# A change to a kernel

A Trainium2 kernel in Tile. Each change is traced through the code before it is run; then its result is given, and at the end why.

## The inputs

From the reference program:

~~~python
D_MODEL = 1024
BATCH = 1
SEQ = 512
DEPTH = 2
GRID_W = 64
CTX_LEN = 256
EPS = 1e-6
N_MIXERS = 4
D_MIX = D_MODEL
D_GROUP = D_MIX // N_MIXERS
A_HEADS = 4
A_DH = D_GROUP // A_HEADS
B_HEADS = 4
B_DH = D_GROUP // B_HEADS
WIN_H = 8
WIN_W = 16
C_HEADS = 4
C_DV = D_GROUP // C_HEADS
C_DK = C_DV // 2
C_GATE_RANK = 16
C_GATE_NORM = 16.0
D_HEADS = 4
D_NOPE = D_GROUP // D_HEADS
D_V = D_GROUP // D_HEADS
D_ROPE = D_NOPE // 2
ROPE_FREQS = D_ROPE // 4
ROPE_BASE = 10000.0
D_Q_RANK = 3 * D_GROUP // 4
D_KV_RANK = D_GROUP // 2
MLA_SCALE = (D_NOPE + D_ROPE) ** -0.5
Q_BLOCK = 128
CHUNK = 64
N_GROUPS = 4
EXPERTS_PER_GROUP = 8
N_EXPERTS = N_GROUPS * EXPERTS_PER_GROUP
TOP_K = 2
D_EXPERT = D_MODEL // 4
MOE_BLOCK = 256
IN_SIZES = (
    D_GROUP, D_GROUP, D_GROUP, D_GROUP, D_GROUP,
    D_GROUP, D_GROUP, D_GROUP,
    C_HEADS * C_DK, C_HEADS * C_DK, C_HEADS * C_DV, C_HEADS * C_DV,
    C_GATE_RANK, C_GATE_RANK,
    D_Q_RANK, D_KV_RANK, D_ROPE,
)
~~~

The reference program's inputs, by name, type and shape:

~~~text
x: float32 [1, 512, 1024]
c: float32 [1, 1024]
ctx: float32 [1, 256, 1024]
c_ctx: float32 [1024]
w_mod: float32 [2, 1024, 6144]
b_mod: float32 [2, 6144]
norm1_g: float32 [2, 1024]
norm2_g: float32 [2, 1024]
w_in: float32 [2, 1024, 3200]
w_out: float32 [2, 1024, 1024]
hgrn_lb_logits: float32 [2, 2, 256]
hgrn_norm_g: float32 [2, 256]
na_rpb: float32 [2, 4, 15, 31]
gla_wg_f: float32 [2, 16, 128]
gla_bg_f: float32 [2, 128]
gla_wg_b: float32 [2, 16, 128]
gla_bg_b: float32 [2, 128]
gla_norm_g: float32 [2, 256]
mla_q_norm_g: float32 [2, 192]
mla_w_uq: float32 [2, 192, 384]
mla_kv_norm_g: float32 [2, 128]
mla_w_ukv: float32 [2, 128, 512]
moe_w_rg: float32 [2, 1024, 4]
moe_b_rg: float32 [2, 4]
moe_w_re: float32 [2, 1024, 32]
moe_b_re: float32 [2, 32]
moe_w_gu: float32 [2, 32, 1024, 512]
moe_w_dn: float32 [2, 32, 256, 1024]
final_norm_g: float32 [1024]
~~~

## The kernel

This version passes the check below. Parts that the changes do not touch are left out, as marked.

~~~python
import math
from contextlib import ExitStack
import numpy as np
import concourse.bass as bass
import concourse.tile as tile
from concourse import mybir
from concourse._compat import with_exitstack
F32 = mybir.dt.float32
F32R = mybir.dt.float32r
BF16 = mybir.dt.bfloat16
I32 = mybir.dt.int32
AF = mybir.ActivationFunctionType
ALU = mybir.AluOpType
AX = mybir.AxisListType
P = 128
D = 1024
KT = 8
NT = 6
T = 768
CTXN = 256
DEPTH = 2
EPS = 1e-6
NEXP = 32
OOB = 1 << 20
C_H, C_NA, C_G, C_M = 0, 1280, 2048, 2848
# ... lines 26 to 32 stand in the diff
    cst = {}
    j = np.arange(P)[:, None]
    i = np.arange(P)[None, :]
    ident = (j == i).astype(f)
# ... lines 37 to 40 left out
    cst["masks"] = np.concatenate([ident, m_up, m_lo, half, ustrict], axis=1)
# ... lines 42 to 45 left out
    C = np.zeros((32, 512), f)
    S = np.zeros((32, 512), f)
    for d in range(32):
        a, part, q = d // 16, (d % 16) // 8, d % 8
        C[d] = co[:, a, q]
        S[d] = si[:, a, q] * (f(-1) if part == 0 else f(1))
    cst["rope"] = np.stack([C, S], axis=0)
    win = np.full((P, 4, 3, 16), -1e30, f)
    for tq in range(4):
        for m3 in range(3):
# ... lines 56 to 59 left out
            cs = np.clip(cq - 8, 0, 48)
# ... lines 61 to 71 left out
def hybrid_kernel(ctx: ExitStack, tc: tile.TileContext, a: dict, out: bass.AP, dbg=None, stop=None):
    nc = tc.nc
    V, S, G, TE = nc.vector, nc.scalar, nc.gpsimd, nc.tensor
    def dump(name, ap, dst=None):
        if dbg is not None and name in dbg:
# ... lines 77 to 82 left out
    class Pools(ExitStack):
        def pool(self, name, side="left", bufs=1):
            return self.enter_context(tc.tile_pool(name=name, bufs=bufs, side=side, reuse_waits="tile"))
        def close(self):
            if self in stacks:
                stacks.remove(self)
            if rings and rings[-1][0] is self:
                rings.pop()
            super().close()
    def pools():
        p = Pools()
        stacks.append(p)
# ... lines 95 to 98 left out
        for st_ in reversed(list(stacks)):
            st_.close()
        return True
    base = ctx.enter_context(ExitStack())
# ... lines 103 to 113 stand in the diff
            cur["pools"].close()
        cur["name"], cur["pools"] = name, pools()
# ... lines 116 to 139 stand in the diff
    def open_ring(n):
        p_ = pools()
        rings.append((p_, p_.pool("ring", side="right"), n))
        return p_
    def ring(shape, dtype=F32):
        _, p_, n_ = rings[-1]
        return p_.tile(shape, dtype, name="w", tag="w", bufs=n_)
# ... lines 147 to 152 left out
    ident, m_up, m_lo, halves, ustr = (masks[:, n, :] for n in range(5))
# ... lines 154 to 168 left out
    G.iota(iota_i, pattern=[[1, 64]], base=0, channel_multiplier=0)
# ... lines 170 to 172 left out
    G.iota(row1_i, pattern=[[2 * P, NT], [1, 2]], base=1, channel_multiplier=2)
# ... lines 174 to 195 left out
    pt = ppt()
# ... lines 197 to 203 left out
    V.tensor_tensor(lbt, lbt, bc(lbm, 0, 2), op=ALU.subtract)
# ... lines 205 to 207 left out
    V.tensor_tensor(lbt, lbt, bc(lbm, 0, 2), op=ALU.mult)
# ... lines 209 to 218 left out
    V.tensor_tensor(llb, llb, lz, op=ALU.add)
    llb_d = cp.tile([P, 4], F32, name="llb_d")
    V.tensor_tensor(llb_d, llb[:, 1], llb[:, 0], op=ALU.subtract)
    def mm(o, lhsT, rhs, start, stop, **kw):
        TE.matmul(o, lhsT, rhs, start=start, stop=stop, **kw)
    def rstd_of(dst, ss, n):
        S.activation(dst, ss, AF.Ln, bias=eps[0:dst.shape[0]], scale=1.0 / n)
        S.activation(dst, dst, AF.Exp, scale=-0.5)
    def rstd_col(ss, n):
        G.tensor_scalar(ss, ss, 1.0 / n, EPS, op0=ALU.mult, op1=ALU.add)
        G.tensor_tensor(ss, ss, mhalf, op=ALU.pow)
    def col_load(dst, vec, n, eng=None):
        with nc.allow_non_contiguous_dma(reason="small"):
            (eng or nc.sync).dma_start(dst, vec.rearrange("(k p) -> p k", k=n))
    def row_bcast(dst, vec):
        n = vec.shape[-1]
# ... lines 235 to 238 left out
    for t_ in bmt:
        V.memset(t_, 0.0)
    def modulation(L, gs):
        for g in gs:
            cs = slice(g * 512, (g + 1) * 512)
# ... lines 244 to 250 stand in the diff
                    nc.sync.dma_start(wt, a["w_mod"][L, k * P:(k + 4) * P, cs].rearrange("(k p) c -> p k c", p=P))
                for j in range(4):
                    mm(pm[32 * j:32 * j + 32, 0:P], cT[:, k, :], wt[:, k % 4, j * P:(j + 1) * P], k == 0, k == KT - 1)
# ... lines 254 to 262 stand in the diff
                for w in range(2):
                    V.scalar_tensor_tensor(ABs[L][:, w, 1], ABs[L][:, w, 1], 1.0, g1, op0=ALU.add, op1=ALU.mult)
            if g in (8, 9):
# ... lines 266 to 270 left out
                V.scalar_tensor_tensor(mr, mr, 1.0, g2, op0=ALU.add, op1=ALU.mult)
            if g >= 4:
                for w in range(2):
                    nc.sync.dma_start(MOD[L][w, cs].rearrange("(j c) -> j c", j=4),
                                      mr.rearrange("(j r) c -> j r c", r=32)[:, w, :])
            yield
    def mod_bcast(wk, L, v, w, tag):
        t = wk.tile([P, D], F32, name=tag, tag=tag, bufs=1)
        row_bcast(t, MOD[L][w, v * D:(v + 1) * D])
        return t
    def layer(L):
        last = L == DEPTH - 1
        qt0 = 2 if last else 0
        N = NT - qt0
# ... lines 285 to 295 left out
        class Env:
            safe = False
            def __init__(self, ni, ns):
                self.ni, self.ns = ni, ns
            def i(self, shape=(P, T), dtype=F32):
                return self.wi.tile(list(shape), dtype, name="i", tag="i", bufs=self.ni)
            def s(self, shape=(P, T), dtype=F32):
                return self.ws.tile(list(shape), dtype, name="s", tag="s", bufs=self.ns)
            def small(self, shape, nm, bufs=2, dtype=F32):
                return (self.ws or self.wi).tile(list(shape), dtype, name=nm, tag=nm, bufs=bufs)
        class Units(Env):
            nm = "u"
            def i(self, shape=(P, T), dtype=F32):
                return self.wi.tile(list(shape), dtype, name=self.nm, tag="u", bufs=self.ni)
            s = i
# ... lines 311 to 314 left out
        def weave(*gens):
            st_ = [[g_, 0, n_] for g_, n_ in gens]
            while st_:
                s_ = min(st_, key=lambda e_: e_[1] / e_[2])
                try:
                    next(s_[0])
                    s_[1] += 1
                except StopIteration:
                    st_.remove(s_)
        def take(g_, n_):
            for _ in range(n_):
                try:
                    next(g_)
                except StopIteration:
                    return
                yield
        def chain(*gens):
            for g_ in gens:
                yield from g_
        def norm1(E, halloc, from_y):
            n1 = pools()
            wk = n1.pool("n1p")
            AB = ABs[L]
# ... lines 338 to 354 left out
            for w in (1, 0):
                t0, cnt = TOKS[w]
                ts_ = slice(t0, t0 + cnt)
                for k in range(KT):
                    pt = ppt()
                    for n in range(cnt // P):
                        TE.transpose(pt[:, n * P:(n + 1) * P], xn[t0 // P + n][:, k * P:(k + 1) * P], ident)
                    sc, bi = AB[:, w, 1, k:k + 1], AB[:, w, 0, k:k + 1]
# ... lines 363 to 387 left out
        def fm(E, wt, c0, M, evac, groups=(0, 1)):
# ... lines 389 to 417 left out
        def safe_att(E, hpp, dk, q, k, d, cc, qsc, gsc, att):
            for li, s in enumerate((64, 32, 16, 8, 4, 2, 1, 0)):
# ... lines 420 to 435 left out
                for h in range(hpp):
                    sl = slice(h * dk, h * dk + dk)
                    for n in qtiles:
                        pa = pmm()
                        ts_ = slice(n * P, (n + 1) * P)
# ... lines 441 to 444 left out
        def recurrence(E, npt, hpp, dk, q_of, kg_of, v_of, qsc, gsc, blk, levels, gate_of, gcol, orow, safe, flag):
# ... lines 446 to 448 left out
            def prepare(q2, d):
# ... lines 450 to 458 left out
                dec = E.small([P, NT], "dec", 3)
                if shared:
                    mid = v3(cc, P)[:, :, P // 2 - 1 if d == 0 else P // 2]
                    un = E.small([P, NT], "un")
                    V.tensor_tensor(un, end, mid, op=ALU.subtract)
                    if d == 0:
                        V.tensor_tensor(dec[:, 0:5], un[:, 0:5], mid[:, 1:6], op=ALU.add)
                    else:
                        V.tensor_tensor(dec[:, 3:6], un[:, 2:5], mid[:, 3:6], op=ALU.add)
                        V.tensor_tensor(dec[:, 0:1], un[:, 5:6], mid[:, 0:1], op=ALU.add)
                        V.tensor_tensor(dec[:, 1:2], un[:, 0:1], mid[:, 1:2], op=ALU.add)
                    for sl in ((slice(0, 5),) if d == 0 else (slice(0, 2), slice(3, 6))):
                        S.activation(dec[:, sl], dec[:, sl], AF.Exp, scale=gsc)
                else:
                    e0, e1 = E.s(), E.s()
                    dd = e1 if d == 0 else e0
                    V.tensor_tensor(v3(dd, P), at_of(c, P, P - 1), v3(cc, P), op=ALU.subtract)
                    S.activation(e0, c if d == 0 else dd, AF.Exp, scale=gsc)
# ... lines 477 to 483 stand in the diff
                    if safe:
                        for t_ in atts[q2]:
                            V.memset(t_, 0.0)
                if safe:
                    safe_att(E, hpp, dk, q, k, d, cc, qsc, gsc, atts[q2])
                else:
# ... lines 490 to 492 left out
                    if shared:
                        e1, e0 = kb
                q0s[q2, d] = e0
                sts[q2, d] = (e1, dec)
            def states(q2, d):
                e1, dec = sts[q2, d]
                order = [0, 1, 2, 3, 4, 5] if d == 0 else [1, 0, 5, 4, 3, 2]
                kT = E.s((P, NT, P))
                for n0, n1 in tgroups(0, 4):
                    pt = ppt()
                    for n in range(n0, n1):
                        TE.transpose(pt[:, (n - n0) * P:(n - n0 + 1) * P], e1[:, n * P:(n + 1) * P], ident)
# ... lines 505 to 512 left out
                for a_, n in enumerate(order[:-1]):
                    nx = order[a_ + 1]
# ... lines 515 to 533 left out
            def outputs(q2):
                for f in range(W // P):
                    gate = gate_of(q2 * (W // P) + f)
                    full = None
                    for n0, n1 in tgroups(qt0, 4):
                        m = n1 - n0
                        po = ppt()
                        for n in range(n0, n1):
# ... lines 542 to 546 left out
                            for d in range(2):
                                if (d == 0 and n == 0) or (d == 1 and n == 1):
                                    continue
                                for hh in range(2):
                                    h = 2 * f + hh
                                    sl = slice(h * dk, h * dk + dk)
# ... lines 553 to 559 left out
                        ts_ = slice(n0 * P, n1 * P)
# ... lines 561 to 575 left out
        def within(E, hpp, dk, q, k, d, cc, qsc, gsc, att, blk, levels, flag, kb):
# ... lines 577 to 579 left out
            for li, s in enumerate(levels):
                half = [slice(0, s), slice(s, 2 * s)]
# ... lines 582 to 584 left out
                for dst, sg, hs, c_, src in ((lk, ksg, kp, 1.0, k), (lq, -ksg, qp, qsc, q)):
                    o_ = v3(dst[:, li], s)
                    V.tensor_tensor(o_, v3(cc, 2 * s)[:, :, hs], ref, op=ALU.subtract)
                    S.activation(o_, o_, AF.Exp, scale=sg)
                    V.scalar_tensor_tensor(o_, o_, c_, v3(src, 2 * s)[:, :, hs], op0=ALU.mult, op1=ALU.mult)
            yield
            bk, bq = E.s(), E.s()
            V.tensor_tensor(v3(bq, blk), v3(cc, blk), at_of(cc, blk, blk // 2 - 1 if d == 0 else blk // 2), op=ALU.subtract)
            ends = bass.AP(tensor=bq.tensor, offset=bq.offset, ap=[list(bq.ap[0]), [blk, T // blk], [blk - 1, 2]])
            V.tensor_reduce(flag, ends, axis=AX.XY, op=ALU.max, apply_absolute_value=True)
            if gsc != 1.0:
                G.tensor_scalar(flag, flag, gsc, None, op0=ALU.mult)
# ... lines 597 to 603 stand in the diff
            for h in range(hpp):
                sl = slice(h * dk, h * dk + dk)
                for n0, n1 in tgroups(qt0, 4):
                    pa = pmm().rearrange("p (a b) -> p a b", b=P)
                    for n in range(n0, n1):
                        t0 = n * P
                        u = n - n0
                        mm(pa[:, u, :], bk[sl, t0:t0 + P], bq[sl, t0:t0 + P], True, True, skip_group_check=True)
                        for li, s in enumerate(levels):
                            for b0 in range(0, P, 2 * s):
                                bs = slice((t0 + b0) // 2, (t0 + b0) // 2 + s)
                                lo, hi = slice(b0, b0 + s), slice(b0 + s, b0 + 2 * s)
                                jj, ii = (lo, hi) if d == 0 else (hi, lo)
                                mm(pa[jj, u, ii], lk[sl, li, bs], lq[sl, li, bs], True, True, skip_group_check=True)
# ... lines 618 to 620 left out
                    else:
                        tb = E.s((P, 4, P))
                        V.tensor_tensor(tb[:, 0:m], pa[:, 0:m], bc(m_lo, 0, m), op=ALU.mult)
                        G.tensor_tensor(att[h][:, n0:n1], att[h][:, n0:n1], tb[:, 0:m], op=ALU.add)
                    yield
        lo0 = qt0 * P
        def silus(E, c0, pieces, spill=None):
            u = [E.i(), E.i()]
            pieces.extend(u)
            wt = wchunk(E, [(c0, 256)])
            for q2 in range(2):
                if last:
                    V.memset(u[q2][:, 0:lo0], 0.0)
                t_ = E.i()
                def ev(p, t0, cnt, w, q2=q2, t_=t_):
                    S.copy(u[q2][:, t0:t0 + cnt], p)
                    V.tensor_scalar_max(t_[:, t0:t0 + cnt], p, -87.0)
                yield from fm(E, wt, q2 * P, P, ev, qgroups)
                ts_ = slice(lo0, T)
                S.activation(t_[:, ts_], t_[:, ts_], AF.Exp, scale=-1.0)
                S.activation(t_[:, ts_], t_[:, ts_], AF.Ln, bias=1.0)
                S.activation(t_[:, ts_], t_[:, ts_], AF.Exp, scale=-1.0)
                G.tensor_tensor(u[q2][:, ts_], u[q2][:, ts_], t_[:, ts_], op=ALU.mult)
                if spill is not None:
                    nc.sync.dma_start(GD[spill + q2][:, lo0:T], u[q2][:, lo0:T])
                yield
# ... lines 647 to 723 left out
        def na_project(E, nq, nk, nv):
            wt = wchunk(E, [(C_NA + 512, 256)])
            nv.extend(v_tiles(E))
            def ev(p, n):
                if n < 2:
                    V.tensor_copy(nv[n], p)
                else:
                    t_ = E.small([P, 256], "nvt", 2)
# ... lines 732 to 734 left out
            for m in range(4):
                src = NVD.rearrange("(r m c) d -> m r c d", m=4, c=16)[m]
                nc.sync.dma_start(nv[2 + m], src)
            wt = wchunk(E, [(C_NA, 256)])
            nq.extend((E.i(), E.i()))
            for q2 in range(2):
                yield from fm(E, wt, q2 * P, P, lambda p, t0, cnt, w, q2=q2: S.activation(
                    perm(nq[q2][:, t0:t0 + cnt], w), nat(p, w), AF.Copy, scale=0.125), qgroups)
            wt = wchunk(E, [(C_NA + 256, 256)])
            nk.extend((E.i(), E.i()))
            for q2 in range(2):
                yield from fm(E, wt, q2 * P, P,
# ... lines 747 to 760 stand in the diff
                if i < len(steps):
                    yield from first(*steps[i])
                if i:
                    yield from second(*steps[i - 1])
        def weighted(E, sums, vs, PT, dst, src=lambda p_: p_):
            V.reciprocal(sums, sums)
            r64 = E.small([P, 2, 64], "r64", 2)
            V.tensor_copy(r64, sums.unsqueeze(2).to_broadcast([P, 2, 64]))
            po = ppo()
            for hh in range(2):
# ... lines 771 to 780 stand in the diff
            nc.sync.dma_start(win, a["k_win"].rearrange("p (a b c) -> p a b c", a=4, b=3))
            rp = a["na_rpb_pad"][L]
            for r in range(8):
# ... lines 784 to 786 left out
            for h in range(4):
                if h % 2 == 0:
                    btu = E.i((P, 2, 8, 48))
                bt = btu[:, h % 2]
                src = bass.AP(tensor=SHR.tensor, offset=SHR.offset + h * 960 + 7 * 64 + 15, ap=[[RW2, P], [64, 8], [1, 48]])
# ... lines 792 to 823 stand in the diff
                todo[hp, tq] = (mx, sbs, nkey, keys)
                yield
            def values(hp, tq):
# ... lines 827 to 835 stand in the diff
                    weighted(E, mx[:, 2:4], vs, PT, fulls[hp][:, (tq + 2) * P:(tq + 3) * P])
                else:
                    weighted(E, mx[:, 2:4], vs, PT, lperm(fulls[hp], tq), lambda p_: p_.rearrange("p (r c) -> p r c", c=16))
                if tq == 3:
                    odone(E, 2 + hp, fulls[hp])
                yield
            todo = {}
            yield from ahead([(hp, tq) for hp in range(2) for tq in range(0 if last else -2, 4)], scores, values)
        def mla_project(E, cs):
            c0, c1 = E.i(), E.i()
            wt = wchunk(E, [(C_M, 128), (C_M + 192, 128)])
            yield from fm(E, wt, 0, P, lambda p, t0, cnt, w: S.copy(c0[:, t0:t0 + cnt], p), qgroups)
            yield from fm(E, wt, P, P, lambda p, t0, cnt, w: S.copy(c1[:, t0:t0 + cnt], p))
            cs.extend((c0, c1))
        def c2_project(E, c2):
            wt = wchunk(E, [(C_M + 128, 64), (C_M + 320, 32), (C_G + 768, 32)])
            yield from fm(E, wt, 0, P, lambda p, t0, cnt, w: S.copy(c2[:, t0:t0 + cnt], p))
        def mla_norms(E, cs, c2, r):
            c0, c1 = cs
            rope = [E.s((P, 512)) for _ in range(2)]
# ... lines 856 to 899 left out
        def mla_qkv(E, hu, cs, c2, w_, r):
# ... lines 901 to 909 left out
            qs, ks = ([hu() for _ in range(4)] for _ in range(2))
# ... lines 911 to 915 left out
            sl = slice(64, 96)
# ... lines 917 to 921 left out
            mv = [E.s((P, 3, 256)) for _ in range(2)]
            mv = [mv[n // 3][:, n % 3, :] for n in range(NT)]
# ... lines 924 to 928 left out
            for t_ in (2, 0, 1):
                if t_ == 2:
                    qr = E.s()
                for w in (0, 1):
                    t0, cnt = TOKS[w]
                    ts_ = slice(t0, t0 + cnt)
                    if w in qgroups:
# ... lines 936 to 938 left out
                        if t_ == 2 and w == 0:
                            rt = E.s((P, 512))
                            S.copy(rt, pm)
                            rotate(qr[:, ts_], rt, slice(0, P))
                        elif t_ == 2:
                            S.copy(qr[:, ts_], pm[:, 0:cnt])
                        else:
                            for hh in range(2):
                                S.copy(qs[2 * t_ + hh][pln[hh], ts_], pm[pln[hh], 0:cnt])
                    if t_ < 2:
                        pm = ppj()
                        mm(pm[:, 0:cnt], wk_[:, t_, :], c1[:, ts_], True, True)
                        for hh in range(2):
                            S.copy(ks[2 * t_ + hh][pln[hh], ts_], pm[pln[hh], 0:cnt])
                    yield
                if t_ == 2:
                    for h in range(4):
                        nc.sync.dma_start(qs[h][rot[h % 2], lo0:T], qr[32 * h:32 * h + 32, lo0:T])
            r.extend((qs, ks, mv))
        def mla(E, r):
            qs, ks, mv = r
            fulls, todo = {}, {}
# ... lines 961 to 977 stand in the diff
                todo[hp, n] = (mx, sbs, nkey)
                yield
            def values(hp, n):
# ... lines 981 to 991 stand in the diff
                yield
            yield from ahead([(hp, n) for hp in range(2) for n in qtiles], scores, values)
        if L:
# ... lines 995 to 1000 left out
        def hsplit(k):
            return tuple(hp_.tile([P, T], F32R, name="h", tag="h", bufs=2 * KT) for _ in range(2))
        def hu(shape=(P, T)):
            return hp_.tile(list(shape), F32, name="h", tag="h", bufs=2 * KT)
        E = Units(NU, 0)
# ... lines 1006 to 1008 left out
        def odone(E_, c, full):
            if 2 <= c < 6 and not E_.safe:
# ... lines 1011 to 1018 left out
        def restore(E_):
            for c in range(2, 6):
                u = E_.s()
                nc.sync.dma_start(u[:, lo0:T], OD[c - 2][:, lo0:T])
                osave(c, u)
# ... lines 1024 to 1029 stand in the diff
        drain(c2_project(E, c2), gla_project(E, gqk, gv))
        weave((gla(E, gqk, gv, c2, False), 38),
              (chain(silus(E, C_G + 512, gg, 2), na_project(E, nq, nk, nv), hgrn_z(E, zz, 0)), 24))
        phase("N")
        weave((na(E, nq, nk, nv), 60),
# ... lines 1035 to 1041 stand in the diff
        Em = Units(*(((8, 0), (13, 0))[L]))
        Em.wi = Em.ws = um.pool("um", side="right")
        Em.small, Em.nm = E.small, "um"
        def mods():
            if L == 0:
# ... lines 1047 to 1053 stand in the diff
        phase("P")
        fm_ = rp_.tile([P, 1], F32, name="fmax", tag="fmax", bufs=1)
        V.tensor_reduce(fm_, flags, axis=AX.X, op=ALU.max)
        pt = ppt()
        TE.transpose(pt[0:1, 0:P], fm_, ident)
        fx = rp_.tile([1, 1], F32, name="fx", tag="fx", bufs=1)
        V.tensor_reduce(fx, pt[0:1, 0:P], axis=AX.X, op=ALU.max)
# ... lines 1061 to 1064 left out
        with tc.If(strong > RANGE_MAX):
            E2 = Env(14, 18)
            E2.safe = True
            for part in range(2):
# ... lines 1069 to 1071 left out
                E2.wi, E2.ws = u4.pool("u4"), None
                q_s, gate_s, z_s, v_s = ([] for _ in range(4))
                g_s = []
                if part == 0:
                    drain(silus(E2, C_H, q_s), silus(E2, C_H + 1024, gate_s, 0), hgrn_z(E2, z_s, 0), hgrn_z(E2, z_s, 1),
                          hgrn_v(E2, v_s))
                else:
                    c2_s = E2.i()
                    drain(silus(E2, C_G + 512, gate_s, 2), gla_project(E2, q_s, v_s), c2_project(E2, c2_s))
# ... lines 1081 to 1099 left out
        def wslot():
            i = pieces[0] % NW
            pieces[0] += 1
            for p_, n_ in slots:
                if i < n_:
                    return wpools[p_].tile([P, 2048], F32, name=f"w{p_}", tag=f"w{p_}", bufs=n_)
# ... lines 1106 to 1126 left out
        wk = ph.pool("outp")
        ws = range(1 if last else 2)
# ... lines 1129 to 1141 left out
        for gi, tiles in enumerate(tgroups_):
            for c in range(4):
                cs = slice(c * 256, (c + 1) * 256)
# ... lines 1145 to 1174 left out
            for n in tiles:
# ... lines 1176 to 1186 left out
                for g in range(2):
                    pt = ppt()
# ... lines 1189 to 1203 left out
        wk = pr.pool("rout", side="right")
# ... lines 1205 to 1208 left out
        V.tensor_reduce(m1, gl, axis=AX.X, op=ALU.max)
        eq = sm([4], "eq4")
        i4 = bc(iota[:, 0:4], 0, N)
        V.tensor_tensor(eq, gl, m1.to_broadcast([P, N, 4]), op=ALU.is_equal)
        V.scalar_tensor_tensor(eq, eq, -64.0, i4, op0=ALU.mult, op1=ALU.add)
        gs = sm([1], "gs")
        V.tensor_reduce(gs, eq, axis=AX.X, op=ALU.min)
        V.tensor_scalar(gs, gs, 64.0, None, op0=ALU.add)
        ohg = sm([4], "ohg")
        V.tensor_tensor(ohg, i4, gs.to_broadcast([P, N, 4]), op=ALU.is_equal)
        ex = sm([4], "ex4")
        V.tensor_tensor(ex, gl, m1.to_broadcast([P, N, 4]), op=ALU.subtract)
        S.activation(ex, ex, AF.Exp)
        pg = sm([1], "pg")
        V.tensor_reduce(pg, ex, axis=AX.X, op=ALU.add)
# ... lines 1224 to 1229 left out
        V.tensor_reduce(m1, e8, axis=AX.X, op=ALU.max)
        V.tensor_tensor(e8, e8, m1.to_broadcast([P, N, 8]), op=ALU.subtract)
        S.activation(e8, e8, AF.Exp)
        V.tensor_reduce(m1, e8, axis=AX.X, op=ALU.add)
        V.reciprocal(m1, m1)
        V.tensor_tensor(e8, e8, m1.to_broadcast([P, N, 8]), op=ALU.mult)
# ... lines 1236 to 1239 left out
        for r in range(2):
            mw = sm([1], f"w{r}")
# ... lines 1242 to 1256 left out
        V.tensor_tensor(wsum, wv_[0], wv_[1], op=ALU.add)
        V.reciprocal(wsum, wsum)
        V.tensor_tensor(wsum, wsum, pg, op=ALU.mult)
# ... lines 1260 to 1268 left out
        pm = pmm()
# ... lines 1270 to 1291 left out
        def slot_table(wk, b0, nb, toki, dsti):
            pI = pmm()[:, 0:32].rearrange("p (b a) -> p b a", b=2)
            for b in range(nb):
# ... lines 1295 to 1300 left out
                for n in qtiles:
                    for r in range(2):
                        for h in range(2):
                            mm(pI[64 * h:64 * h + 64, b, :], ohs[r][:, n, :],
                               MR[:, r, n].rearrange("p (a t) -> p t a", t=2)[:, h], n == qt0 and r == 0,
                               n == NT - 1 and r == 1, skip_group_check=True)
# ... lines 1307 to 1313 left out
        tabs = [[rp_.tile([P, 1, 16], I32, name=f"{n_}{b}", tag=f"{n_}{b}", bufs=1) for n_ in ("tok", "dst")]
                for b in range(2)]
        for b in range(2):
            slot_table(wk, b, 1, *tabs[b])
        pr.close()
        ph.close()
        if halt(f"route{L}"):
            return False
# ... lines 1322 to 1329 stand in the diff
        def gather(xg, tid):
            G.indirect_dma_start(out=xg, out_offset=None, in_=H2,
                                 in_offset=bass.IndirectOffsetOnAxis(ap=tid, axis=0),
                                 bounds_check=T - 1, oob_is_err=False)
        def block_in(xg):
            xT = wk.tile([P, KT, P], F32, name="xT", tag="xT", bufs=2)
            for g in range(2):
                pt = ppt()
                for u in range(4):
                    k = 4 * g + u
                    TE.transpose(pt[:, u * P:(u + 1) * P], xg[:, k * P:(k + 1) * P], ident)
                (S.copy if g else V.tensor_copy)(xT[:, 4 * g:4 * g + 4, :], pt.rearrange("p (a b) -> p a b", b=P))
            return xT
        def block_up(w_, xT):
            pm = pmm()
            for k in range(KT):
                for h in range(2):
                    hs = slice(64 * h, 64 * h + 64)
                    mm(pm[hs, :], xT[:, k, hs], w_[h][k // 4][:, k % 4, :], k == 0, k == KT - 1)
# ... lines 1349 to 1352 left out
        def block_down(w_, ac, dst):
            pt = ppt()
            for u in range(2):
                TE.transpose(pt[:, u * P:(u + 1) * P], ac[:, u * P:(u + 1) * P], ident)
            aT = wk.tile([P, 2, P], F32, name="aT", tag="aT", bufs=2)
            V.tensor_copy(aT, pt[:, 0:256].rearrange("p (a b) -> p a b", b=P))
            ye = wk.tile([P, D], F32, name="ye", tag="ye", bufs=2)
            py = psc()
            for c in range(2):
                for k in range(2):
                    for h in range(2):
                        hs = slice(64 * h, 64 * h + 64)
                        mm(py[hs, c, :], aT[:, k, hs], w_[h][2][:, k, c * 512:(c + 1) * 512], k == 0, k == 1)
                (S.copy if c else V.tensor_copy)(ye[:, c * 512:(c + 1) * 512], py[:, c, :])
            G.indirect_dma_start(out=Y2, out_offset=bass.IndirectOffsetOnAxis(ap=dst, axis=0), in_=ye, in_offset=None,
                                 bounds_check=2 * T - 1, oob_is_err=False)
        NP = NEXP // 2
# ... lines 1370 to 1377 stand in the diff
        for p_ in range(-1, NP):
            prefetch(max(0, min(6 * max(p_, 0) + NW, 3 * NEXP) - len(loaded)), False)
            w_ = [loaded[6 * p_ + 3 * h:6 * p_ + 3 * h + 3] for h in range(2)] if p_ >= 0 else None
# ... lines 1381 to 1390 stand in the diff
            if p_ < 0:
                continue
            block_down(w_, acs.pop(p_), tabs[0][1][:, 0, p_:p_ + 1])
            with tc.If(cregs[p_] > 64):
                block_down(w_, block_up(w_, block_in(xgx[p_ % 2])), tabs[1][1][:, 0, p_:p_ + 1])
        with tc.If(cregs[NP] > 128):
            for b in range(2, 12, 2):
                t_, d_ = (wk.tile([P, 2, 16], I32, name=n_, tag=n_, bufs=1) for n_ in ("ti", "di"))
                slot_table(wk, b, 2, t_, d_)
                for i_, v_ in enumerate((t_, d_)):
                    for b_ in range(2):
                        nc.sync.dma_start(TBL[:, :, (b - 2 + b_) * 2 + i_].rearrange("a p -> p a"), v_[:, b_, :])
            pieces[0] = 0
            with tc.For_i(0, NP) as e:
                w_ = [[expert_part(wgu[bass.ds(e * 2 + h, 1)].rearrange("o k c -> (o k) c"),
# ... lines 1406 to 1409 left out
                for b in range(10):
                    gather(xgs[b % 2], ix[:, 2 * b:2 * b + 1])
# ... lines 1412 to 1424 left out
    rp_ = base.enter_context(tc.tile_pool(name="rp", bufs=1, side="left", reuse_waits="tile"))
# ... lines 1426 to 1430 left out
    wk = fp.pool("fin")
# ... lines 1432 to 1434 left out
    for n in range(2, NT):
# ... lines 1436 to 1440 left out
        o_ = wk.tile([P, D], F32, name="o_", tag="o_", bufs=2)
        S.activation(o_, xt, AF.Square, accum_out=ss)
        rstd_col(ss, D)
        V.scalar_tensor_tensor(o_, xt, ss, gf, op0=ALU.mult, op1=ALU.mult)
# ... lines 1445 to 1471 left out
~~~

## The check

Each version is built for the chip and then run in the instruction-level simulator with its race detector on. The run must end, and the outputs must be finite and agree with the reference within bounds. A version can fail by a data race, a semaphore race, a deadlock, NaN or inf, wrong values, a read of memory that it has not written, or a refusal by the build. The simulator fills memory that was never written with NaN and refuses most reads of bytes that still belong to an earlier tile. Tile gives a tile its slot at its first write; tiles of one tag take their slots in the order in which the code first writes them, while other ready work may be reordered; a deadlock over slots is found when the kernel is built.

## Change 1, to the kernel above

~~~diff
--- before.py
+++ after.py
@@ -26,7 +26,7 @@
 RANGE_MAX = 40
 RING = 5
 SLOTS = ((2, 10, 2, 4), (4, 10, 2, 2))
-NU = 33
+NU, NX = 26, 7
 TOKS = ((256, 512), (0, 256))
 def constants():
     f = np.float32
@@ -103,11 +103,10 @@
     cp = base.enter_context(tc.tile_pool(name="cp", bufs=1, side="left", reuse_waits="tile"))
     dr = base.enter_context(tc.tile_pool(name="dr", bufs=1, space=bass.MemoryType.DRAM))
     PHASES = dict(P=dict(pj=(2, 1), mm=(4, 1), pt=(2, 1)),
-                  N=dict(sc=(2, 2), pj=(2, 1), at=(1, 1), po=(1, 1)),
-                  C=dict(sc=(2, 2), at=(1, 1), mm=(1, 1), pt=(1, 1), hb=(1, 1)),
+                  N=dict(s3=(1, 3), pj=(2, 1), at=(2, 1), po=(1, 1)),
+                  C=dict(s3=(1, 3), at=(2, 1), mm=(1, 1), pt=(1, 1), hb=(1, 1)),
                   M=dict(mm=(3, 1), sc=(1, 2), pt=(2, 1), po=(1, 1)))
-    ALIAS = dict(po="pt", md="mm", pj="sc", at="pt")
-    HALF = dict(po=0, md=256)
+    ALIAS = dict(po="pt", md="mm", at="pt")
     cur = {}
     def phase(name):
         if cur:
@@ -116,24 +115,33 @@
         cur["pool"] = {t: cur["pools"].enter_context(
             tc.tile_pool(name=f"ps{name}{t}", bufs=1, space=bass.MemoryType.PSUM, reuse_waits="tile"))
             for t in PHASES[name]}
-        cur["hb"] = psum("hb") if "hb" in PHASES[name] else None
+        for t in ("hb", "s3"):
+            cur[t] = psum(t) if t in PHASES[name] else None
+        cur["pj"] = cur["md"] = 0
     def psum(tag):
         tags = PHASES[cur["name"]]
         if tag not in tags:
-            if cur["hb"] is not None and tag in HALF:
-                return cur["hb"][:, HALF[tag]:HALF[tag] + 256]
             tag = ALIAS[tag]
         n, banks = tags[tag]
-        return cur["pool"][tag].tile([P, 512] if banks == 1 else [P, banks, 512], F32, name=tag, tag=tag, bufs=n)
+        return cur["pool"][tag].tile([P, 512 * banks] if banks != 2 else [P, 2, 512], F32, name=tag, tag=tag, bufs=n)
     def pmm():
         return psum("mm")
     def ppj():
-        t = psum("pj")
-        return t[:, 0, :] if len(t.shape) == 3 else t
+        if "pj" in PHASES[cur["name"]]:
+            return psum("pj")
+        cur["pj"] += 1
+        o = cur["pj"] % 3 * 512
+        return cur["s3"][:, o:o + 512]
     def ppt():
         return psum("pt")
     def ppo():
-        return psum("po")
+        return cur["hb"][:, 0:256] if cur["hb"] is not None else psum("po")
+    def pmd():
+        if cur["hb"] is None:
+            return psum("md")[:, 0:P]
+        cur["md"] += 1
+        o = 256 + cur["md"] % 2 * P
+        return cur["hb"][:, o:o + P]
     def psc():
         return psum("sc")
     rings = []
@@ -244,7 +252,7 @@
             bt = bmt[g % 2]
             for w in range(2):
                 nc.sync.dma_start(bt.rearrange("(j r) c -> j r c", r=32)[:, w, :], a["b_mod"][L, cs].rearrange("(j c) -> j c", j=4))
-            pm = psum("md")
+            pm = pmd()
             for k in range(KT):
                 if k % 4 == 0:
                     wt = ring([P, 4, 512])
@@ -254,9 +262,9 @@
             mr = cp.tile([P, P], F32, name="mr", tag="mr", bufs=2)
             V.tensor_tensor(mr, pm[:, 0:P], bt, op=ALU.add)
             if g < 4:
-                TE.transpose(pm[:, P:2 * P], mr, ident)
+                TE.transpose(pm[:, 0:P], mr, ident)
                 V.tensor_copy(ABs[L][:, :, g // 2, 4 * (g % 2):4 * (g % 2) + 4],
-                              pm[:, P:2 * P].rearrange("p (j c) -> p c j", j=4)[:, 0:2, :])
+                              pm[:, 0:P].rearrange("p (j c) -> p c j", j=4)[:, 0:2, :])
             if g == 3:
                 g1 = cp.tile([P, KT], F32, name="g1", tag="g1", bufs=1)
                 col_load(g1, a["norm1_g"][L], KT)
@@ -477,7 +485,7 @@
                     S.activation(e1, dd if d == 0 else cc, AF.Exp, scale=gsc)
                     S.activation(dec, end, AF.Exp, scale=gsc)
                     V.scalar_tensor_tensor(e0, e0, qsc, q, op0=ALU.mult, op1=ALU.mult)
-                    V.tensor_tensor(e1, e1, k, op=ALU.mult)
+                    (V if safe else G).tensor_tensor(e1, e1, k, op=ALU.mult)
                 yield
                 if d == 0:
                     atts[q2] = [E.s((P, NT, P)) for _ in range(hpp)]
@@ -597,7 +605,7 @@
             V.tensor_scalar(bq, bq, RANGE_MAX / gsc, -RANGE_MAX / gsc, op0=ALU.min, op1=ALU.max)
             S.activation(bk, bq, AF.Exp, scale=ksg)
             S.activation(bq, bq, AF.Exp, scale=-ksg)
-            V.tensor_tensor(bk, bk, k, op=ALU.mult)
+            G.tensor_tensor(bk, bk, k, op=ALU.mult)
             V.scalar_tensor_tensor(bq, bq, qsc, q, op0=ALU.mult, op1=ALU.mult)
             kb.extend((bk, bq))
             yield
@@ -747,14 +755,14 @@
                               lambda p, t0, cnt, w, q2=q2: V.tensor_copy(perm(nk[q2][:, t0:t0 + cnt], w), nat(p, w)))
         def lperm(ap, m):
             return ap[:, CTXN:T].rearrange("p (r m c) -> p m r c", m=4, c=16)[:, m]
-        def transposed(E, sb, nkey):
+        def transposed(E, sb, nkey, odd):
             pT = E.s((P, NT, P))
             for u0 in range(0, nkey // P, 4):
                 m = min(4, nkey // P - u0)
                 pt = psum("at")
                 for u in range(m):
                     TE.transpose(pt[:, u * P:(u + 1) * P], sb[:, (u0 + u) * P:(u0 + u + 1) * P], ident)
-                (S.copy if u0 else V.tensor_copy)(pT[:, u0:u0 + m, :], pt[:, 0:m * P].rearrange("p (a b) -> p a b", b=P))
+                (S.copy if odd or u0 else V.tensor_copy)(pT[:, u0:u0 + m, :], pt[:, 0:m * P].rearrange("p (a b) -> p a b", b=P))
             return pT
         def ahead(steps, first, second):
             for i in range(len(steps) + 1):
@@ -771,10 +779,11 @@
                 mm(po[64 * hh:64 * hh + 64, P:2 * P], r64[:, hh], ident, True, True, skip_group_check=True)
             rs = E.small([P, P], "rs", 2)
             S.copy(rs, po[:, P:2 * P])
-            for i, v_ in enumerate(vs):
+            for i in range(len(vs[0])):
                 for hh in range(2):
+                    v_ = vs[hh][i]
                     mm(po[64 * hh:64 * hh + 64, 0:P], v_[:, 64 * hh:64 * hh + 64], PT[hh][:, i, :], i == 0,
-                       i == len(vs) - 1, skip_group_check=True)
+                       i == len(vs[0]) - 1, skip_group_check=True)
             V.tensor_tensor(dst, src(po[:, 0:P]), src(rs), op=ALU.mult)
         def na(E, nq, nk, nv):
             win = E.small([P, 4, 3, 16], "win", 1)
@@ -792,32 +801,34 @@
                 nc.sync.dma_start(bt, src)
                 bts.append(bt)
             bms = [E.i((P, 768)) for _ in range(2)]
-            for t_ in bms:
-                G.memset(t_[:, 384:640], 0.0)
+            G.memset(bms[0][:, 512:768], 0.0)
+            G.memset(bms[1][:, 0:256], 0.0)
             fulls = {}
             def scores(hp, tq):
                 keys = [m for m in (tq - 1, tq, tq + 1) if 0 <= m < 4] if tq >= 0 else []
                 nwin = len(keys) * P
                 nkey = nwin + CTXN
                 qs_ = slice((tq + 2) * P, (tq + 3) * P)
-                scs = [psc().rearrange("p a b -> p (a b)") for _ in range(2)]
+                s3 = cur["s3"]
                 for hh in range(2):
                     sl = slice(64 * hh, 64 * hh + 64)
-                    mm(scs[hh][:, 512:512 + CTXN], nq[hp][sl, qs_], nk[hp][sl, 0:CTXN], True, True)
+                    c_, w_ = ((512, 512 - nwin), (768, 1024))[hh]
+                    mm(s3[:, c_:c_ + CTXN], nq[hp][sl, qs_], nk[hp][sl, 0:CTXN], True, True, skip_group_check=True)
                     if keys:
-                        mm(scs[hh][:, 512 - nwin:512], nq[hp][sl, qs_], nk[hp][sl, (2 + keys[0]) * P:(3 + keys[-1]) * P],
-                           True, True)
+                        mm(s3[:, w_:w_ + nwin], nq[hp][sl, qs_], nk[hp][sl, (2 + keys[0]) * P:(3 + keys[-1]) * P],
+                           True, True, skip_group_check=True)
                         m30 = keys[0] - tq + 1
                         m31 = m30 + len(keys)
-                        G.tensor_tensor(bms[hh][:, 384 - nwin:384].rearrange("p (m r c) -> p m r c", r=8, c=16),
+                        w_ -= 768 * hh
+                        G.tensor_tensor(bms[hh][:, w_:w_ + nwin].rearrange("p (m r c) -> p m r c", r=8, c=16),
                                         bts[2 * hp + hh].rearrange("p r (m c) -> p m r c", c=16)[:, m30:m31],
                                         bc(win[:, tq, m30:m31, :], 1, 8), op=ALU.add)
                 yield
                 mx = E.small([P, 4], "mx", 4)
                 sbs = [E.s() for _ in range(2)]
                 for hh in range(2):
-                    V.tensor_tensor_reduce(out=sbs[hh][:, 0:nkey], in0=scs[hh][:, 512 - nwin:512 + CTXN],
-                                           in1=bms[hh][:, 384 - nwin:640], scale=-1.0, scalar=3e38, op0=ALU.add, op1=ALU.min,
+                    V.tensor_tensor_reduce(out=sbs[hh][:, 0:nkey], in0=s3[:, (768 - nkey, 768)[hh]:(768, 768 + nkey)[hh]],
+                                           in1=bms[hh][:, (768 - nkey, 0)[hh]:(768, nkey)[hh]], scale=-1.0, scalar=3e38, op0=ALU.add, op1=ALU.min,
                                            accum_out=mx[:, hh:hh + 1])
                     S.activation(sbs[hh][:, 0:nkey], sbs[hh][:, 0:nkey], AF.Exp, bias=mx[:, hh:hh + 1], scale=-1.0,
                                  accum_out=mx[:, 2 + hh:3 + hh])
@@ -827,9 +838,10 @@
                 mx, sbs, nkey, keys = todo.pop((hp, tq))
                 PT = []
                 for hh in range(2):
-                    PT.append(transposed(E, sbs[hh], nkey))
+                    PT.append(transposed(E, sbs[hh], nkey, hh))
                     yield
-                vs = [nv[n][:, hp * P:(hp + 1) * P] for n in [2 + m for m in keys] + [0, 1]]
+                win_ = [2 + m for m in keys]
+                vs = [[nv[n][:, hp * P:(hp + 1) * P] for n in o_] for o_ in (win_ + [0, 1], [0, 1] + win_)]
                 if hp not in fulls:
                     fulls[hp] = E.s()
                 if tq < 0:
@@ -961,17 +973,18 @@
             def scores(hp, n):
                 nkey = T if n >= 2 else CTXN
                 ts_ = slice(n * P, (n + 1) * P)
-                scs = [psc() for _ in range(2)]
+                s3 = cur["s3"]
                 for hh in range(2):
-                    for u0 in range(0, nkey, 512):
-                        un = min(512, nkey - u0)
-                        sl = slice(0, 96 + 32 * hh)
-                        mm(scs[hh][:, u0 // 512, 0:un], qs[2 * hp + hh][sl, ts_], ks[2 * hp + hh][sl, u0:u0 + un], True, True)
+                    for u0, un in (((0, 512), (512, 256)), ((0, 256), (256, 512)))[hh]:
+                        if u0 < nkey:
+                            sl = slice(0, 96 + 32 * hh)
+                            mm(s3[:, 768 * hh + u0:768 * hh + min(u0 + un, nkey)], qs[2 * hp + hh][sl, ts_],
+                               ks[2 * hp + hh][sl, u0:min(u0 + un, nkey)], True, True, skip_group_check=True)
                 yield
                 mx = E.small([P, 4], "mx", 4)
                 sbs = [E.s() for _ in range(2)]
                 for hh in range(2):
-                    scf = scs[hh].rearrange("p a b -> p (a b)")[:, 0:nkey]
+                    scf = s3[:, 768 * hh:768 * hh + nkey]
                     V.tensor_reduce(mx[:, hh:hh + 1], scf, axis=AX.X, op=ALU.min)
                     S.activation(sbs[hh][:, 0:nkey], scf, AF.Exp, bias=mx[:, hh:hh + 1], scale=-1.0,
                                  accum_out=mx[:, 2 + hh:3 + hh])
@@ -981,11 +994,11 @@
                 mx, sbs, nkey = todo.pop((hp, n))
                 PT = []
                 for hh in range(2):
-                    PT.append(transposed(E, sbs[hh], nkey))
+                    PT.append(transposed(E, sbs[hh], nkey, hh))
                     yield
                 if hp not in fulls:
                     fulls[hp] = E.s()
-                weighted(E, mx[:, 2:4], [mv[i][:, hp * P:(hp + 1) * P] for i in range(nkey // P)], PT,
+                weighted(E, mx[:, 2:4], [[mv[i][:, hp * P:(hp + 1) * P] for i in range(nkey // P)]] * 2, PT,
                          fulls[hp][:, n * P:(n + 1) * P])
                 if n == NT - 1:
                     odone(E, 6 + hp, fulls[hp])
@@ -1024,6 +1037,9 @@
                 yield
         u2 = pools()
         E.wi = E.ws = u2.pool("u2")
+        Ex = Units(NX, 0)
+        Ex.wi = Ex.ws = u2.pool("ux")
+        Ex.small, Ex.nm = E.small, "ux"
         nq, nk, nv, hq, hg, gg, zz, gs, hv, gqk, gv, cs, mw, mr_ = ([] for _ in range(14))
         ln_exp()
         c2 = E.i()
@@ -1035,7 +1051,7 @@
               (chain(silus(E, C_H, hq), hgrn_gates(E, zz, gs, 0), hgrn_v(E, hv), hgrn_z(E, zz, 1)), 18))
         hgrn_ = hgrn(E, zz, gs, hv, hq, False)
         phase("C")
-        weave((take(hgrn_, 8), 8), (chain(mla_project(E, cs), silus(E, C_H + 1024, hg, 0), mla_norms(E, cs, c2, mw)), 12))
+        weave((take(hgrn_, 8), 8), (chain(mla_project(E, cs), mla_norms(Ex, cs, c2, mw), silus(E, C_H + 1024, hg, 0)), 12))
         rn.close()
         rn = open_ring(2)
         um = pools()
@@ -1047,7 +1063,7 @@
                 yield from modulation(0, range(4, 12))
                 yield from modulation(1, range(12))
         weave((hgrn_, 48),
-              (chain(mla_qkv(Em, hu, cs, c2, mw, mr_), restore(E), mla(Em, mr_)), 72), (mods(), 20))
+              (chain(mla_qkv(Em, hu, cs, c2, mw, mr_), restore(Ex), mla(Em, mr_)), 72), (mods(), 20))
         um.close()
         rn.close()
         u2.close()
@@ -1322,8 +1338,8 @@
         wk = eb.pool("moeb")
         wpools[2] = eb.pool("moew2", side="right")
         wpools[3] = eb.pool("moew3")
-        NX = 3
-        xgs = [wk.tile([P, D], F32, name=f"xg{i}") for i in range(NX)]
+        NG = 3
+        xgs = [wk.tile([P, D], F32, name=f"xg{i}") for i in range(NG)]
         xgx = [wk.tile([P, D], F32, name=f"xgx{i}") for i in range(2)]
         for t_ in xgs + xgx:
             G.memset(t_, 0.0)
@@ -1370,8 +1386,8 @@
         cregs = [nc.values_load(cnti[0:1, p_:p_ + 1], min_val=0, max_val=T) for p_ in range(NP + 1)]
         def rows(p_):
             if p_ < NP:
-                gather(xgs[p_ % NX], tabs[0][0][:, 0, p_:p_ + 1])
-        for p_ in range(NX):
+                gather(xgs[p_ % NG], tabs[0][0][:, 0, p_:p_ + 1])
+        for p_ in range(NG):
             rows(p_)
         acs = {}
         xT = None
@@ -1381,10 +1397,10 @@
             nx = p_ + 1
             if nx < NP:
                 wn = [loaded[6 * nx + 3 * h:6 * nx + 3 * h + 3] for h in range(2)]
-                xT = xT or block_in(xgs[nx % NX])
-                rows(nx + NX)
+                xT = xT or block_in(xgs[nx % NG])
+                rows(nx + NG)
                 acs[nx] = block_up(wn, xT)
-                xT = block_in(xgs[(nx + 1) % NX]) if nx + 1 < NP else None
+                xT = block_in(xgs[(nx + 1) % NG]) if nx + 1 < NP else None
             if nx < NP:
                 with tc.If(cregs[nx] > 64):
                     gather(xgx[nx % 2], tabs[1][0][:, 0, nx:nx + 1])
~~~

### Trace

**Step 1. The hunks, in order.**
- `NU` goes from 33 to 26; new `NX = 7`.
- `PHASES`: N and C replace `sc` (2 × 2 banks) by one 3-bank tile `s3`, and `at` gets 2 slots. `HALF` and the alias `pj="sc"` go.
- `phase` takes `hb` and `s3` once per phase. `ppj` rotates over the banks of `s3`. `ppo` returns `hb[:, 0:256]`; `pmd` alternates over `hb[:, 256:384]` and `hb[:, 384:512]`.
- `modulation`: the transpose lands on `pm[:, 0:P]`.
- `prepare`, `within`: two SBUF multiplies move to GpSimd.
- `transposed`: copy engine chosen by `odd`.
- `weighted`: one value list per head.
- `na`: scores packed into `s3`, new `bms` layout, new key order for head 1.
- `mla`: scores packed into `s3` at offsets 0 and 768.
- New pool `ux` with 7 slots for `mla_norms` and `restore`; `mla_norms` now precedes `silus`.
- MoE: local `NX` renamed `NG`.

**Step 2. Do the banks fit?** N: 3 + 2 + 2 + 1 = 8. C: 3 + 2 + 1 + 1 + 1 = 8. `psc` is left only in `block_down` among the printed lines, and phase M keeps `sc`. SBUF: 26 + 7 = 33 units of 768 × 4 = 3072 bytes, as before. The local `NX = 3` in `layer` would have shadowed the global at `Units(NX, 0)`; the rename removes it, and every printed use now reads `NG`.

**Step 3. Does a matmul output cross a bank?** `na`, largest `nwin` = 384: head 0 writes context to 512:768 and window to 128:512; head 1 writes context to 768:1024 and window to 1024:1408. `mla`: head 0 writes 0:512 and 512:768, head 1 writes 768:1024 and 1024:1536. For `nkey` = 256: 0:256 and 768:1024. Each range lies inside one 512-column bank. All are single `start=True` matmuls, and the Trainium skill ("PSUM — Partial Sum Buffer") states that such a matmul clears bits, not data, so neighbours in bank 1 keep their scores.

**Step 4. Do the two heads of `na` collide in bank 1?** The lines:
`sl = slice(64 * hh, 64 * hh + 64)`
`c_, w_ = ((512, 512 - nwin), (768, 1024))[hh]`
`mm(s3[:, c_:c_ + CTXN], nq[hp][sl, qs_], nk[hp][sl, 0:CTXN], True, True, skip_group_check=True)`
- Head 0 reads both operands from partitions 0:64, head 1 from 64:128, K = 64 each. The Trainium skill ("TensorE: Matmul & The Clock Gate") states that the row tile follows the operands' start partition and that matmuls in distinct row groups run concurrently. These are row tiles 0 and 64.
- Both outputs cover all 128 partitions, so all four quadrants.
- Head 0's context output is 512:768 and head 1's is 768:1024. Both are bank 1 of `s3`.
- First trip, L = 0, `hp` = 0, `tq` = -2: `keys` is empty, so the two context matmuls are consecutive on TensorE: row tile 0 into bank 1, then row tile 64 into bank 1, 256 columns each.
- Middle trip, `tq` = 1: row 0 to bank 1, row 0 to bank 0, row 64 to bank 1, row 64 to bank 2. One matmul stands between, with no wait.
- Last trip, `tq` = 3: the same sequence with `nwin` = 256.
- Does anything separate them? The byte ranges are disjoint, no other engine touches bank 1 between the two writes, and the first reader, `tensor_tensor_reduce`, comes after the `yield`. Tile gives two TensorE instructions queue order only. Queue order fixes start and end order but lets the two overlap.
- The old line `scs = [psc()... for _ in range(2)]` gave each head its own tile and banks; that separation is removed.
The PSUM page cited in step 3 states that different row tiles may not write one bank at the same time, that software must synchronise them, and that a collision was measured from 4 fp32 columns up. Finding: a PSUM bank conflict on bank 1.

**Step 5. Are the `na` values right?** `tq` = 1, `nkey` = 640. Head 0: `in0 = s3[:, 128:768]`, `in1 = bms[0][:, 128:768]`; bias written at `w_` = 128:512, zeros at 512:768. Head 1: `in0 = s3[:, 768:1408]`, `in1 = bms[1][:, 0:640]`; zeros at 0:256, bias at 1024 − 768 = 256 to 640. Key order is window then context for head 0, context then window for head 1, matching `(win_ + [0, 1], [0, 1] + win_)`. At `tq` < 0 the reads are `bms[0][:, 512:768]` and `bms[1][:, 0:256]`, exactly the two memsets. In `ahead`, `scores(i)` finishes reading `s3` into `sbs` before `scores(i+1)` writes it, and N has its own `pj`. Indices agree.

**Step 6. The same question for `mla`.** `sl = slice(0, 96 + 32 * hh)` starts at partition 0 for both heads, so both use row position 0 and no second row tile enters bank 1. `ppj` in C also writes `s3`, which is now a slice without slot release, so only program order protects it. `chain(mla_qkv, restore, mla)` finishes `mla_qkv` before `mla.scores`, and the printed `pm = ppj()` is copied out before its `yield`. Whether `hgrn` calls `ppj` during `mla` lies in lines left out.

**Step 7. The shared bank `hb`.** `modulation` runs its eight-step accumulation, the add into `mr`, the transpose and the copy before its one printed `yield`; `weighted` has no `yield`. So the two accumulation groups are not interleaved in program order. `V.tensor_tensor(mr, pm[:, 0:P], bt)` reads `pm` before `TE.transpose(pm[:, 0:P], mr, ident)` overwrites it, and the transpose depends on `mr`, which orders them. The transpose reaches `hb` only for `modulation(1, range(12))`, g < 4.

**Step 8. The GpSimd moves.** `e1`, `k` and `bk` come from `E.s()` or `E.i()`, all SBUF, so the operands are legal. The writers are `S.activation(e1, ...)` and `S.activation(bk, ...)`, cross-engine dependencies that Tile tracks. `S.copy` out of `at` reads PSUM, which ScalarE may do.

**Step 9. Do 26 and 7 slots suffice?** `restore(Ex)` takes four tiles from `ux`. `mla_norms(Ex, ...)` takes two `rope` tiles and further ones in lines 856 to 899, which are left out, so the live count cannot be formed. The same holds for the 26 slots of `u`. A slot deadlock at build time cannot be shown from the printed lines.

**Step 10. Weighing.** The printed lines show one fault: two row tiles writing bank 1 of `s3` in `na.scores`, back to back on the first trip of layer 0, on every schedule, in phase N before any phase C access. A slot deadlock in `u` or `ux` would be met earlier, at build, but it is only possible and depends on omitted counts. Indices, bank totals and operands are sound. The forecast is a PSUM bank conflict, reported as a data race.

Verdict before the run: it fails with a data race (chance of passing: 22 in 100).

### Result

The version failed with a data race.

~~~text
PsumBankConflict: PSUM bank conflict (core 0): PE WRITE(s3_1867) and the earlier PE WRITE(s3_1867) both use PSUM bank 1, partitions 0-31, and nothing orders them: the earlier instruction is PE instruction #1140 and engine PE is only synchronized with PE instructions through #1138. PSUM collision: two Tensor Engine matmuls from different row tiles (stationary operands at SBUF partitions 0 and 64, tiling mode 64x128) write the same PSUM bank quadrant (partitions 0-127 and 0-127) without ordering. The PE array runs different row tiles of one tiling mode concurrently; on trn2 this is NRT error 1004 (PSUM_COLLISION) at 4 or more fp32 columns per matmul and silently wrong sums at 1-2 columns.
Prior Instruction I-1888 :  PE Matmult out=[dt.float32@s3_1867_set+512:[[1536, 128], [1, 256]]] in=[dt.float32@u_1487_set:[[768, 64], [1, 256]], dt.float32@u_1334_set:[[768, 64], [1, 128]]] start_tensor_calc=True stop_tensor_calc=True tile_size=(64, 128) tile_position=(0, 0) 
Current Instruction I-1889 :  PE Matmult out=[dt.float32@s3_1867_set+768:[[1536, 128], [1, 256]]] in=[dt.float32@u_1487_set+49152:[[768, 64], [1, 256]], dt.float32@u_1334_set+49152:[[768, 64], [1, 128]]] start_tensor_calc=True stop_tensor_calc=True tile_size=(64, 128) tile_position=(64, 0) 
~~~

## Trying a fix

Step 4 found this fault. I-1888 is head 0's context matmul, `s3` + 512 at tile_position (0, 0); I-1889 is head 1's, + 768 at (64, 0). Two heads of 640 columns must share a bank of three, so a wait is needed: head 0's reduce should precede head 1's matmuls.

~~~diff
--- before.py
+++ after.py
@@ -824,8 +824,8 @@
                                         bts[2 * hp + hh].rearrange("p r (m c) -> p m r c", c=16)[:, m30:m31],
                                         bc(win[:, tq, m30:m31, :], 1, 8), op=ALU.add)
-                yield
-                mx = E.small([P, 4], "mx", 4)
-                sbs = [E.s() for _ in range(2)]
-                for hh in range(2):
+                    if hh == 0:
+                        yield
+                        mx = E.small([P, 4], "mx", 4)
+                        sbs = [E.s() for _ in range(2)]
                     V.tensor_tensor_reduce(out=sbs[hh][:, 0:nkey], in0=s3[:, (768 - nkey, 768)[hh]:(768, 768 + nkey)[hh]],
                                            in1=bms[hh][:, (768 - nkey, 0)[hh]:(768, nkey)[hh]], scale=-1.0, scalar=3e38, op0=ALU.add, op1=ALU.min,
~~~

Head 0's `tensor_tensor_reduce` reads bank 1 before head 1's matmul writes it. Tile serializes two engines on one bank, so TensorE waits for VectorE, which waited for head 0. The next trip's head 0 write likewise waits for head 1's reduce. The `sbs` tiles keep their write order, so a new slot deadlock is unlikely. The main risk is a phase C fault on `s3` or `hb` that the early stop hid. Chance of passing: 77 in 100.

The patched version passed the check.

The run confirms that head 0's reduce between the heads orders the bank 1 writes, and the check found no phase C fault behind the first one; the patched version was not run on a chip. This cures the fault and keeps the packed `s3`. It still leaves no overlap of head 1's score matmuls with head 0's reduce, including the window matmul into bank 2, which did not need the wait. `mla` needs none: both heads use row position 0.

## Why change 1 failed

The deciding rule, from the Trainium skill ("PSUM — Partial Sum Buffer"), is that different row tiles of one tiling mode must not write one bank × quadrant unordered, even at disjoint columns. Before the change, a separate two-bank `sc` tile per head protected the same `sl` lines.

A chip would be harmed: skill page and message give error 1004 from 4 columns up, and these matmuls write 256 (not run on a chip).

The trace in hindsight. Step 4 decided it, and its finding holds on the `tq` = -2 trip.

Four steps rested on left-out lines: step 6 (whether `hgrn` calls `ppj` during `mla`), step 7 (the phase in which layer 0's first modulation groups run), step 8 (the origin of `k`) and step 9 (live counts in `u` and `ux`).

The slot deadlock held possible in steps 9 and 10 did not occur: the failing version built and ran, and the patched version passed. The patched version keeps `s3=(1, 3)` in phases N and C, so the doubt of step 6 about `ppj` during `mla` produced no fault in the check, though the printed lines still do not show whether `hgrn` calls it.

To carry over. When a change packs several matmul outputs into one PSUM tile, set each output's bank (column ÷ 512 for fp32) beside its operands' start partition. Two different row tiles of one tiling mode writing the same bank × quadrant are not separated by disjoint columns or queue order; separate banks, one row position for both (as in `mla`), or a wait or an explicit drain between them cures it.
